# A change to a kernel

A Trainium2 kernel in raw Bass. Each change is traced through the code before it is run; then its result is given, and at the end why.

## The inputs

From the reference program:

~~~python
D_MODEL = 1024
BATCH = 1
SEQ = 256
DEPTH = 4
N_MIXERS = 3
N_LAYERS_A = (DEPTH + 2) // 3
N_LAYERS_B = (DEPTH + 1) // 3
N_LAYERS_C = DEPTH // 3
A_HEADS = 8
A_DK = 128
A_DV = 128
A_QK_W = A_HEADS * A_DK
A_V_W = A_HEADS * A_DV
A_CONV = 4
A_CHUNK = 64
A_IN_W = 2 * A_QK_W + 2 * A_V_W + 2 * A_HEADS
B_DH = 64
B_HEADS = D_MODEL // (2 * B_DH)
B_BLOCK = 128
REL_BUCKETS = 32
REL_MAX_DIST = 128
C_CHUNK = 128
C_HALF = 2 * D_MODEL
C_GROUPS = 8
C_GW = C_HALF // C_GROUPS
N_EXPERTS = 16
N_GROUPS = 4
EXPERTS_PER_GROUP = N_EXPERTS // N_GROUPS
TOP_K = 2
D_EXPERT = 512
DN_ALPHA = (2 * DEPTH) ** 0.25
DN_BETA = (8 * DEPTH) ** -0.25
EPS = 1e-5
kernel_name = "hybrid_deltanet_diffattn_gmlp_groupmoe"
_drawn_inputs = setup_inputs
def setup_inputs(seed: int = 0) -> dict:
    key = jax.random.key(seed)
    ks = iter(jax.random.split(key, 40))
    f32 = jnp.float32
    def nrm(shape, scale):
        return jax.random.normal(next(ks), shape, f32) * scale
    def gain(shape):
        return 1.0 + nrm(shape, 0.02)
    nA, nB, nC = N_LAYERS_A, N_LAYERS_B, N_LAYERS_C
    a_decay = jax.random.uniform(next(ks), (nA, A_HEADS), f32, 1.0, 16.0)
    dt = jnp.exp(jax.random.uniform(next(ks), (nA, A_HEADS), f32, math.log(1e-3), math.log(1e-1)))
    return {
        "x": nrm((BATCH, SEQ, D_MODEL), 1.0),
        "ln_mix_g": gain((DEPTH, D_MODEL)),
        "ln_mix_b": nrm((DEPTH, D_MODEL), 0.02),
        "ln_ffn_g": gain((DEPTH, D_MODEL)),
        "ln_ffn_b": nrm((DEPTH, D_MODEL), 0.02),
        "a_w_in": nrm((nA, D_MODEL, A_IN_W), D_MODEL ** -0.5),
        "a_conv": nrm((nA, A_CONV, 2 * A_QK_W + A_V_W), A_CONV ** -0.5),
        "a_a_log": jnp.log(a_decay),
        "a_dt_bias": dt + jnp.log(-jnp.expm1(-dt)),
        "a_norm_g": gain((nA, A_DV)),
        "a_w_out": nrm((nA, A_V_W, D_MODEL), A_V_W ** -0.5 * DN_BETA),
        "b_w_in": nrm((nB, D_MODEL, 3 * D_MODEL), D_MODEL ** -0.5),
        "b_lambda": nrm((nB, 4, B_DH), 0.1),
        "b_norm_g": gain((nB, 2 * B_DH)),
        "b_w_out": nrm((nB, D_MODEL, D_MODEL), D_MODEL ** -0.5 * DN_BETA),
        "rel_bias": nrm((REL_BUCKETS, B_HEADS), 0.2),
        "c_w_in": nrm((nC, D_MODEL, 2 * C_HALF), D_MODEL ** -0.5),
        "c_ln_g": gain((nC, C_HALF)),
        "c_ln_b": nrm((nC, C_HALF), 0.02),
        "c_w_s": nrm((nC, C_GROUPS, C_CHUNK, C_CHUNK), C_CHUNK ** -0.5),
        "c_b_s": gain((nC, C_GROUPS, C_CHUNK)),
        "c_w_out": nrm((nC, C_HALF, D_MODEL), C_HALF ** -0.5 * DN_BETA),
        "w_router": nrm((D_MODEL, N_EXPERTS), D_MODEL ** -0.5),
        "router_bias": nrm((N_EXPERTS,), 0.01),
        "e_w1": nrm((DEPTH, N_EXPERTS, D_MODEL, D_EXPERT), D_MODEL ** -0.5),
        "e_w3": nrm((DEPTH, N_EXPERTS, D_MODEL, D_EXPERT), D_MODEL ** -0.5),
        "e_w2": nrm((DEPTH, N_EXPERTS, D_EXPERT, D_MODEL), D_EXPERT ** -0.5 * DN_BETA),
    }
def setup_inputs(seed=0):
    import zlib
    import numpy as np
    out = dict(_drawn_inputs(seed))
    spreads = {}
    factors = {'a_norm_g': 2.977, 'b_norm_g': 3.091, 'c_ln_g': 21.365, 'c_ln_b': 46.419, 'c_b_s': 14.085}
    for name, (base, spread) in spreads.items():
        noise = np.random.default_rng([zlib.crc32(name.encode()), seed]).standard_normal(out[name].shape)
        drawn = base * np.exp(spread * noise) if base else spread * noise
        out[name] = __import__('jax').numpy.asarray(drawn.astype(out[name].dtype))
    for name, factor in factors.items():
        out[name] = (out[name] * factor).astype(out[name].dtype)
    return out
~~~

## The kernel

This version passes the check below. Parts that the changes do not touch are left out, as marked.

~~~python
import math
from contextlib import ExitStack
import concourse.bass as bass
from concourse import mybir
F32 = mybir.dt.float32
ACT = mybir.ActivationFunctionType
ALU = mybir.AluOpType
AX = mybir.AxisListType.X
P = 128
D = 1024
SEQ = 256
TT = SEQ // P
KC = D // P
# ... lines 14 to 16 left out
E = 16
# ... lines 18 to 22 left out
EPS = 1e-5
# ... lines 24 to 39 left out
Q = 32
# ... lines 41 to 62 left out
        for tt in range(TT):
# ... lines 64 to 175 left out
def place_units(units):
# ... lines 177 to 184 left out
    for src, last in units:
# ... lines 186 to 192 left out
        for slot, after in free + [(EARLY, None), (LATE, None)]:
            put((i,) + waiting.pop(0), None, slot, after)
        free = []
        for p in range(E // 2):
            for step, part in enumerate(((0, 1), (2, 3), None, (4,), (5,))):
                if part is None:
# ... lines 199 to 207 left out
def trunk(nc, w, out, kinds=ALL_KINDS, with_moe=True):
    at, units = plan(kinds, with_moe, w)
    loads, where = place_units(units)
    n_layers = len(kinds)
    with ExitStack() as ctx:
        def sb(name, shape):
            return ctx.enter_context(nc.sbuf_tensor(name, shape, F32))
        def sem(name):
            return ctx.enter_context(nc.semaphore(name))
        ring = [sb(f"ring{s}", [P, 8, 512]) for s in range(SLOTS)]
        early_slot = sb("early_slot", [P, UNIT])
        H = sb("H", [P, TT, D])
# ... lines 220 to 256 left out
        epsc = sb("epsc", [P, 2])
        warm = sb("warm", [P, 1])
        stats = sb("stats", [P, TT, 24])
        mv = sb("mv", [P, TT, 2])
        rs = sb("rs", [P, 4, TT])
# ... lines 262 to 267 left out
        before = sb("before", [P, 2, 8 + E])
# ... lines 269 to 297 left out
        def rows_of(c):
            return slice(CHUNK * c, CHUNK * c + CHUNK)
# ... lines 300 to 322 left out
        XH = view(0, TT, D)
# ... lines 324 to 339 left out
        bank = [ctx.enter_context(nc.psum_tensor(f"bank{b}", [P, 512], F32)) for b in range(8)]
        filled = [sem(f"filled{b}") for b in range(8)]
        drained = [sem(f"drained{b}") for b in range(8)]
# ... lines 343 to 347 left out
        x_ready = [sem(f"x_ready{tt}") for tt in range(TT)]
        first_in = [sem(f"first_in{c}") for c in range(4)]
        rows_in = sem("rows_in")
        rows_scaled = sem("rows_scaled")
        rel_out = sem("rel_out")
# ... lines 353 to 360 stand in the diff
        sel_ready = sem("sel_ready")
        spread_set = sem("spread_set")
        spots_ready = sem("spots_ready")
        rows_out = sem("rows_out")
        rows_back = sem("rows_back")
        selb_step = sem("selb_step")
        silu_h = sem("silu_h")
# ... lines 368 to 409 left out
        class Chain:
            def __init__(self, eng, s):
                self.eng, self.s, self.n = eng, s, 0
            def then(self, ins):
                ins.then_inc(self.s, 1)
                self.n += 1
            def wait(self):
                self.eng.wait_ge(self.s, self.n)
            def link(self, ins):
                self.then(ins)
                self.wait()
        def wait_data(eng, *key):
            b, n = at[key]
            eng.wait_ge(filled[b], n + 1)
            return bank[b]
        def wait_copy(eng, *key):
            b, n = at[key]
            eng.wait_ge(drained[b], n + 1)
        def reads(j, tt, c, hg):
            return 6 * j + 2 * (2 * tt + c - 1) + hg + 1
        def emptied(ins, *key):
            ins.then_inc(drained[at[key][0]], 1)
# ... lines 432 to 436 left out
        def _(sp):
            def load(s, src):
                sp.dma_start(ring[s][:, :, :], src).then_inc(slot_in[s], 16)
            def load_expert(s, i, p, q, skip=()):
                if q < 4:
                    e, m = p * 2 + q // 2, 4 * (q % 2)
                    flat_slot = [x[:, c * 2048:(c + 1) * 2048] for x in pieces[s] for c in range(2 // len(pieces[s]))]
                    parts = [(flat_slot[n], w[name][i, e].rearrange("(p m) n -> p m n", p=P)[:, m:m + 4, :]) for n, name in enumerate(("e_w1", "e_w3"))]
                else:
                    src = w["e_w2"][i, p * 2 + q % 2].rearrange("(p m) n -> p m n", p=P)
                    share = 4 // len(pieces[s])
                    parts = [(piece, src[:, c * share:(c + 1) * share, :]) for c, piece in enumerate(pieces[s])]
                for c, (piece, src) in enumerate(parts):
# ... lines 450 to 469 left out
            for tt in range(TT):
                sp.dma_start(H[:, tt, :], w["x"][0, tt * P:(tt + 1) * P, :]).then_inc(x_ready[tt], 16)
            brought = 0
            halves_key = {key[0]: key for key, src, slot, after in loads if slot == HALVES and after[0] == "gathered"}
            for key, src, slot, after in loads:
                if key == 1:
                    sp.wait_ge(rows_for_cols, N_ROWS)
                if after is not None and after[0] == "moe" and after[1] == brought:
# ... lines 478 to 481 left out
                if after is not None:
# ... lines 483 to 486 left out
                if src is None and slot == HALVES and after[0] == "gathered":
                    load_expert(slot, *key, (1,))
                elif src is None:
                    load_expert(slot, *key)
                    if slot == LATE and after is None:
# ... lines 492 to 494 left out
                elif key == 0:
                    for c in range(4):
                        cs = slice(c * P, (c + 1) * P)
# ... lines 498 to 500 left out
            for tt in range(TT):
                sp.wait_ge(h_ready, 2 * (2 * n_layers - (0 if with_moe else n_layers)) + tt + 1)
                sp.dma_start(out[0, tt * P:(tt + 1) * P, :], H[:, tt, :]).then_inc(out_done, 16)
            sp.wait_ge(out_done, 16 * TT)
        phases = []
        for i in range(n_layers):
            phases.append((2 * i + 1, 1, i))
            if with_moe:
                phases.append((2 * i + 2, 0, i))
        last_phase = phases[-1][0]
# ... lines 511 to 513 left out
        def _(pool):
# ... lines 515 to 518 left out
            pool.memset(epsc[:, 0:1], EPS).then_inc(consts_set, 1)
            pool.memset(epsc[:, 1:2], L2EPS).then_inc(consts_set, 1)
            for k in range(KC):
                wait_data(pool, "ht", 0, k)
            for tt in range(TT):
                pool.tensor_scalar(H[:, tt, :], H[:, tt, :], ALPHA, None, ALU.mult).then_inc(h_ready, 1)
            ph = 0
            def residual(phase, which, i):
                nonlocal ph
                ph += 1
                pool.wait_ge(rows_in, 32 * ph)
                if phase == last_phase:
                    return
                own.then(pool.tensor_scalar(gB[:, :], gB[:, :], ALPHA, None, ALU.mult))
                pool.tensor_scalar(bB[:, :], bB[:, :], ALPHA, None, ALU.mult).then_inc(rows_scaled, 1)
                if which and with_moe:
                    pool.wait_ge(spots_ready, i + 1)
                    for n in range(2):
                        for tt in range(TT):
                            pool.indirect_dma_start(choice_rows, bass.IndirectOffsetOnAxis(ap=spots[:, n * TT + tt:n * TT + tt + 1], axis=0),
                                                    XH[:, tt, :], None).then_inc(rows_out, 16)
                    return
                pool.wait_ge(rows_scaled, ph)
                own.wait()
                if not which:
                    for k in range(KC):
                        wait_data(pool, "ht", phase, k)
                else:
                    pool.wait_ge(xhat_ready, 6 * i + 4)
                for tt in range(TT):
                    if which:
                        own.then(pool.tensor_tensor(H[:, tt, :].rearrange("t (p k) -> t k p", k=KC), XH[:, tt, :].rearrange("t (k p) -> t k p", k=KC),
                                                    gB[:, :].rearrange("t (p k) -> t k p", k=KC), ALU.mult))
                    else:
                        own.then(pool.tensor_tensor(H[:, tt, :], H[:, tt, :], gB[:, :], ALU.mult))
                own.wait()
                for tt in range(TT):
                    pool.tensor_tensor(H[:, tt, :], H[:, tt, :], bB[:, :], ALU.add).then_inc(h_ready, 1)
# ... lines 557 to 606 left out
            for i, kind in enumerate(kinds):
# ... lines 608 to 611 left out
                if with_moe:
                    residual(2 * i + 2, 0, i)
        @block.scalar
        def _(act):
# ... lines 616 to 625 left out
            for dst, src in rows:
                act.dma_start(dst, src).then_inc(rows_for_cols, 16)
# ... lines 628 to 639 left out
            for dst, src in small:
                act.dma_start(dst, src).then_inc(params_in, 16)
            act.wait_ge(consts_set, 5)
            act.dma_start(rel33[0:REL_BUCKETS, :], w["rel_bias"]).then_inc(params_in, 16)
            def ht_chunks(phase):
                for k in range(0, KC, 2):
                    ps = wait_data(act, "ht", phase, k)
                    c = (0 if phase % 2 else 2) * 32 + (phase - 1) // 2 * 8 + k
                    emptied(a(HT[:, k, :], ps[:, 0:SEQ], ACT.Identity, scale=lncols[:, c:c + 1],
                              bias=lncols[:, c + 32:c + 33]), "ht", phase, k)
# ... lines 650 to 664 stand in the diff
                a(ssq[:, 2, tt, :], ssq[:, 0, tt, :], ACT.Sqrt, bias=epsc[:, 0:1], scale=1.0 / P).then_inc(rms_ready, 1)
            def heads_out_T(i, tt, dst):
                ps = wait_data(act, "oT", i, tt, 0)
                emptied(a(dst(tt)[:, 0:4, :], wide(ps[:, :]), ACT.Copy), "oT", i, tt, 0)
            def delta(i, j, nn):
                def rates():
# ... lines 671 to 674 left out
                    own.link(a(abr[:, 4, :, :], abr[:, 3, :, :], ACT.Exp, scale=-1.0))
                    own.then(a(abr[:, 5, :, :], abr[:, 1, :, :], ACT.Exp, scale=-1.0))
                    own.then(a(abr[:, 4, :, :], abr[:, 4, :, :], ACT.Ln, bias=1.0))
                    a(gsc[:, 7, 0, :], alog[:, j, :], ACT.Exp).then_inc(ab_exp, 1)
# ... lines 679 to 682 left out
                def silu(c):
                    wait_copy(act, "conv", i, c)
                    dst = (qT, kT)[c // 8][:, c % 8, :]
                    a(dst, cv[c % 4], ACT.Silu).then_inc(silu_qkv, 1)
                def tap(c):
                    ps = wait_data(act, "conv", i, c)
                    if c < 16:
                        if c >= 4:
                            act.wait_ge(silu_qkv, 18 * j + c - 3)
                        dst = cv[c % 4]
                    else:
                        dst = vT[:, c - 16, :]
                    a(dst, ps[:, 0:SEQ], ACT.Copy, scale=convcols[:, j, 72 + c:73 + c]).then_inc(tap_ready, 1)
# ... lines 696 to 703 left out
                for c in range(16, 24):
# ... lines 705 to 709 left out
                    emptied(a(lnr[n % 2], ps[:, :], ACT.Ln, bias=epsc[:, 1:2]), "ss", i, n)
                    wait_copy(act, "ss", i, n)
                    a(lnr[n % 2], lnr[n % 2], ACT.Exp, scale=-0.5).then_inc(rnorm, 1)
# ... lines 713 to 720 left out
                own.then(a(gsc[:, 4, :, :], gsc[:, 0, :, :], ACT.Exp))
                a(gsc[:, 5, :, :], gsc[:, 3, :, :], ACT.Exp).then_inc(gexp, 1)
                for tt in range(TT):
                    for hg in range(2):
# ... lines 725 to 727 left out
                        a(half(EGB, hg), wide(ps[:, :]), ACT.Exp).then_inc(egb_ready, 1)
                    for hg in range(2):
                        wait_copy(act, "GB", i, tt, hg)
                        for h in range(4 * hg, 4 * hg + 4):
                            ins = a(DT[tt][:, h, :], DT[tt][:, h, :], ACT.Exp, bias=gsc[:, 2, tt, h:h + 1])
                        ins.then_inc(decay, 1)
                    for hg in range(2):
                        for key, dst in (("Ktok", Ktok), ("Vtok", Vtok)):
                            ps = wait_data(act, key, i, tt, hg)
                            emptied(a(half(dst[tt], hg), wide(ps[:, :]), ACT.Copy), key, i, tt, hg)
# ... lines 738 to 740 left out
                def inverse(tt):
                    for lv in range(1, LEVELS):
# ... lines 743 to 749 left out
                        if lv < LEVELS - 1:
                            for h in (2 * lv - 2, 2 * lv - 1):
                                ins = a(kd[tt][:, h, :], Ktok[tt][:, h, :], ACT.Copy, scale=gsc[:, 5, tt, h:h + 1])
# ... lines 753 to 760 left out
                def state(tt):
                    for c in range(2):
# ... lines 763 to 765 left out
                        emptied(a(NW[c], chunked(ps[:, :]), ACT.Copy, scale=-1.0), "W", i, tt, c)
# ... lines 767 to 778 left out
                def scale_state(tt, c):
                    before = (0, 0) if c else (0, 1)
                    for hg in range(2):
                        act.wait_ge(state_read, reads(j, tt, c, hg))
                        wait_copy(act, "su", i, *before, hg)
                        for h in range(4 * hg, 4 * hg + 4):
                            ins = a(S[:, h, :], S[:, h, :], ACT.Copy, scale=egl[:, tt, h, c:c + 1])
# ... lines 786 to 791 left out
            def attention(i, j):
                if j == 0:
                    act.wait_ge(lam_dot, 1)
                    a(lm[:, 2:4], lm[:, 0:2], ACT.Exp).then_inc(lam_exp, 1)
                for c in range(16):
                    ps = wait_data(act, "qkT", i, c)
                    emptied(a((bq, bk)[c // 8][:, c % 8, :], ps[:, 0:SEQ], ACT.Copy, scale=0.125 if c < 8 else 1.0), "qkT", i, c)
                def v_in(tt, nh):
                    emptied(a(Vb[:, tt, nh * 512:(nh + 1) * 512], wait_data(act, "v", i, tt, nh)[:, :], ACT.Copy), "v", i, tt, nh)
                for h in range(HEADS + 2):
                    if h < HEADS:
                        act.wait_ge(nmax, HEADS * j + h + 1)
                        for m in range(2):
                            a(L[h % 2][:, m, 0:P], L[h % 2][:, m, 0:P], ACT.Exp, bias=sm[:, h, m:m + 1], accum_out=sm[:, h, 4 + m:5 + m])
                            ins = a(L[h % 2][:, m, P:TOEP], L[h % 2][:, m, P:TOEP], ACT.Exp, bias=sm[:, h, 2 + m:3 + m], accum_out=sm[:, h, 6 + m:7 + m])
# ... lines 807 to 817 left out
            def gmlp(i, j):
                for k in range(KC):
                    wait_data(act, "ht", 2 * i, k)
                act.dma_start(gC, bcast(w["c_ln_g"][j], 2048)).then_inc(cpar_in, 16)
                act.dma_start(bC, bcast(w["c_ln_b"][j], 2048)).then_inc(cpar_in, 16)
                act.dma_start(ws, w["c_w_s"][j].rearrange("g t s -> t g s")).then_inc(cpar_in, 16)
                for u in (4, 5, 6, 7, 0, 1, 2, 3):
                    for tt in range(TT):
# ... lines 826 to 833 stand in the diff
            def rows_load(phase, which, i):
                if phase == 1:
                    act.wait_ge(rel_out, 16)
                else:
                    act.wait_ge(h_ready, 2 * phase)
                if not which:
# ... lines 840 to 842 left out
                act.dma_start(gB[:, :], bcast(w[g][i], D)).then_inc(rows_in, 16)
                act.dma_start(bB[:, :], bcast(w[b][i], D)).then_inc(rows_in, 16)
            def toeplitz():
                act.wait_ge(rel_out, 16)
                act.dma_start(flip, w["consts"][:, C_FLIP:C_ALL]).then_inc(toep_in, 16)
                for lo, n, off in ((0, P, P), (P, SEQ, 0)):
# ... lines 849 to 855 stand in the diff
                first = at[("moe", i)]
                def pair(it, lead):
                    more = GATHER_STEPS if lead else 0
                    counted = [act.value_load(counts[0:1, bass.ds(it * 2 + j, 1)], min_val=0, max_val=SEQ) for j in range(2)]
                    def turned(j):
                        b = 2 + j
                        act.wait_ge(filled[b], it * 3 + (first[b] + 2))
                        a(hT[j], bank[b][:, SEQ:].rearrange("p (m c) -> p m c", m=4), ACT.Copy).then_inc(drained[b], 1)
                    for j in range(2):
# ... lines 865 to 868 left out
                        a(sil[j][CAP:, :], bank[b][0:CAP, :], ACT.Silu).then_inc(silu_h, 1)
                        with act.If(counted[j] > CAP):
                            with act.Fori(1, PASSES) as n:
                                with act.If(counted[j] > n * Q + Q):
                                    b0 = act.snap(steps_done)
                                    act.wait_ge(baton, b0 + (more + 2))
                                    a(m_sil[CAP:, 0:SEQ], bank[5][0:CAP, 0:SEQ], ACT.Silu).then_inc(baton, 1)
                                    act.wait_ge(baton, b0 + (more + 5))
                                    a(m_turned[:, 0:SEQ + P], bank[6][:, 0:SEQ + P], ACT.Copy).then_inc(baton, 1)
                                    act.wait_ge(baton, b0 + (more + 7))
                                    a(m_y, bank[7][:, :], ACT.Copy).then_inc(baton, 1)
                                    act.reg_add(steps_done, steps_done, PASS_STEPS + more)
                    for j in range(2):
                        if lead or j:
                            turned(j)
                        if lead and j == 0:
                            for k in range(1, KC, 2):
# ... lines 886 to 889 left out
                                emptied(a(xc[:, k, 0:2 * SEQ], ps[:, :], ACT.Identity, scale=lncols[:, c:c + 1], bias=lncols[:, c + 32:c + 33]), "cg", i, k)
                    for j in range(2):
                        b = 2 + j
                        act.wait_ge(filled[b], it * 3 + (first[b] + 3))
                        for nh in range(2):
                            ins = a(y_[CAP * j:CAP * (j + 1), nh * 512:(nh + 1) * 512], bank[b][nh * CAP:(nh + 1) * CAP, :], ACT.Copy)
                        ins.then_inc(drained[b], 1)
# ... lines 897 to 903 left out
            for i, kind in enumerate(kinds):
# ... lines 905 to 909 left out
                    attention(i, j)
                    for tt in range(TT):
                        heads_root(nn, tt)
                        heads_out_T(i, tt, lambda n: bOT[:, :, n * P:(n + 1) * P])
                    nn += 1
# ... lines 915 to 927 stand in the diff
                    ht_chunks(2 * i + 2)
        @block.vector
        def _(dve):
            v = nc.vector
            own = Chain(dve, v_chain)
            def ht_chunks(phase):
                for k in range(0 if phase == 0 else 1, KC, 1 if phase == 0 else 2):
                    ps = wait_data(dve, "ht", phase, k)
                    if phase == 0:
                        emptied(v.tensor_copy(HT[:, k, :], ps[:, 0:SEQ]), "ht", phase, k)
                    else:
# ... lines 939 to 960 stand in the diff
            def rstd(blocks):
                aggregate((0, 1), blocks)
                root((0, 1))
            def normalise(phase, tt):
                for kh in range(2):
                    dst = src = H[:, tt, kh * 512:(kh + 1) * 512]
                    ready = xhat_ready
                    if phase % 2:
                        dst = XH[:, tt, kh * 512:(kh + 1) * 512].rearrange("t (k p) -> t k p", p=P)
                        src = H[:, tt, :].rearrange("t (p k) -> t k p", k=KC)[:, 4 * kh:4 * kh + 4, :]
                    elif tt:
                        src, ready = bank[6 + kh][:, :], drained[6 + kh]
                    v.tensor_scalar(dst, src, mv[:, tt, 0:1], rs[:, 3, tt:tt + 1], ALU.subtract, ALU.mult).then_inc(ready, 1)
            def layer_norm(phase):
                i = phase // 2 - 1
                first = at[("moe", i)]
                def bank_stats(tt, nh):
                    b = 4 + 2 * tt + nh
                    dve.wait_ge(filled[b], first[b] + E // 2)
                    if tt == 0:
                        dve.wait_ge(drained[b], first[b] + E // 2 - 1)
                        sl = H[:, 0, nh * 512:(nh + 1) * 512]
                        v.tensor_tensor(sl, bank[b][:, :], sl, ALU.add).then_inc(drained[b], 1)
                        dve.wait_ge(drained[b], first[b] + E // 2)
                        block_stats(H, 0, nh)
                    else:
                        own.then(v.bn_stats(stats[:, tt, 6 * nh:6 * nh + 6], bank[b][:, :]))
# ... lines 988 to 994 left out
                if phase == last_phase:
                    dve.wait_ge(rows_in, 32 * len(phases))
                    for tt in range(TT):
                        if tt:
                            root((tt,))
                        for nh in range(2):
                            c = slice(nh * 512, (nh + 1) * 512)
                            src = bank[6 + nh][:, :] if tt else H[:, tt, c]
                            own.then(v.scalar_tensor_tensor(H[:, tt, c], src, mv[:, tt, 0:1], gB[:, c], ALU.subtract, ALU.mult))
                        own.wait()
                        v.scalar_tensor_tensor(H[:, tt, :], H[:, tt, :], rs[:, 3, tt:tt + 1], bB[:, :], ALU.mult, ALU.add).then_inc(h_ready, 1)
# ... lines 1006 to 1009 left out
            def add_mixed(i, out_T):
                for tt in range(TT):
                    for nh in range(2):
                        ps = wait_data(dve, "y", i, tt, nh)
                        sl = H[:, tt, nh * 512:(nh + 1) * 512]
                        emptied(v.tensor_tensor(sl, ps[:, :], sl, ALU.add), "y", i, tt, nh)
                        wait_copy(dve, "y", i, tt, nh)
                        block_stats(H, tt, nh)
                        if out_T is not None and (tt, nh) == (0, 0):
# ... lines 1019 to 1023 left out
            def heads_squares(O_, X2, tt):
                own.wait()
                own.then(v.tensor_tensor(X2, O_(tt), O_(tt), ALU.mult))
            def heads_sums(X2, tt):
                own.wait()
                v.tensor_reduce(ssq[:, 0, tt, :], X2, AX, ALU.add).then_inc(ss_ready, 1)
            def heads_gain(O_, gain, tt):
                own.then(v.tensor_tensor(O_(tt), O_(tt), gain(tt), ALU.mult))
            def heads_scale(nn, O_, scale, tt):
                dve.wait_ge(rms_ready, 2 * nn + tt + 1)
                own.link(v.reciprocal(ssq[:, 1, tt, :], ssq[:, 2, tt, :]))
                own.link(v.tensor_scalar(ssq[:, 3, tt, :], ssq[:, 1, tt, :], scale, None, ALU.mult))
                v.tensor_tensor(O_(tt), O_(tt), ssq[:, 3, tt, :].unsqueeze(2).to_broadcast([P, HEADS, P]), ALU.mult).then_inc(o_ready, 1)
            def heads_out_T(i, tt, dst):
                ps = wait_data(dve, "oT", i, tt, 1)
                emptied(v.tensor_copy(dst(tt)[:, 4:8, :], wide(ps[:, :])), "oT", i, tt, 1)
            def delta(i, j, nn):
                def rates():
# ... lines 1042 to 1048 left out
                    own.then(v.reciprocal(gsc[:, 6, :, :], abr[:, 5, :, :]))
# ... lines 1050 to 1052 left out
                def conv(c):
                    ps = wait_data(dve, "conv", i, c)
                    dve.wait_ge(tap_ready, 24 * j + c + 1)
                    dst = cv[c % 4] if c < 16 else vT[:, c - 16, :]
                    for back in (1, 2, 3):
                        col = 24 * (3 - back) + c
                        ins = v.scalar_tensor_tensor(dst[:, back:SEQ], ps[:, 0:SEQ - back], convcols[:, j, col:col + 1],
                                                     dst[:, back:SEQ], ALU.mult, ALU.add)
# ... lines 1061 to 1063 left out
                def normed(n):
                    dve.wait_ge(rnorm, 8 * j + n + 1)
                    dst = (qT if n < 4 else kT)[:, 2 * (n % 4):2 * (n % 4) + 2, :]
                    sc = float(P) ** -0.5 if n < 4 else 1.0
                    v.scalar_tensor_tensor(dst, dst, sc, lnr[n % 2].rearrange("p (a b) -> p a b", a=2), ALU.mult, ALU.mult).then_inc(qk_normed, 1)
# ... lines 1069 to 1076 left out
                own.then(v.tensor_copy(gsc[:, 0:2, :, :], ps[:, 0:32].rearrange("p (k t h) -> p k t h", k=2, t=TT)))
                own.wait()
# ... lines 1079 to 1083 left out
                for tt in range(TT):
                    for hg in range(2):
                        hs = slice(4 * hg, 4 * hg + 4)
# ... lines 1087 to 1094 left out
                    every = slice(0, HEADS)
# ... lines 1096 to 1112 left out
                def inverse(tt):
# ... lines 1114 to 1134 left out
                    for hg in range(2):
                        wait_copy(dve, "R", i, tt, LEVELS - 1, hg)
                        v.tensor_tensor(half(X, hg), half(X, hg), beta(6, tt, slice(4 * hg, 4 * hg + 4)), ALU.mult).then_inc(scaled_rows, 1)
                    for hg in range(2):
                        ps = wait_data(dve, "XF", i, tt, hg)
                        v.tensor_tensor(half(Tig, hg), chunked(ps[:, 0:256]), beta(4, tt, slice(4 * hg, 4 * hg + 4)), ALU.mult).then_inc(tig_ready, 1)
# ... lines 1141 to 1169 left out
                own.wait()
# ... lines 1171 to 1210 left out
            def gmlp(i, j):
# ... lines 1212 to 1221 left out
                for tt in range(TT):
                    own.link(v.scalar_tensor_tensor(v_[:, tt, :], v_[:, tt, :], mv[:, tt, 0:1], gC, ALU.subtract, ALU.mult))
                    v.scalar_tensor_tensor(v_[:, tt, :], v_[:, tt, :], rs[:, 3, tt:tt + 1], bC, ALU.mult, ALU.add).then_inc(v_ln, 1)
# ... lines 1225 to 1235 left out
            def route(i):
# ... lines 1237 to 1242 left out
                def ranks(x, sets, outp):
# ... lines 1244 to 1251 left out
                    own.wait()
# ... lines 1253 to 1271 left out
            def experts(i, nres):
# ... lines 1273 to 1288 left out
                def pair_x_shift(g):
                    sl = x_[:, 4 * g:4 * g + 4, :]
                    v.tensor_tensor(sl, sl, lncols[:, b_col + 4 * g:b_col + 4 * g + 4].unsqueeze(2).to_broadcast([P, 4, 2 * CAP]),
                                    ALU.add).then_inc(drained[g], 1)
# ... lines 1293 to 1299 left out
                own.wait()
                for n in range(4):
                    src, dst = before[:, n % 2, :], before[:, 1 - n % 2, :]
# ... lines 1303 to 1322 left out
                for n in range(1, PASSES):
                    own.then(v.tensor_scalar(m_place[:, :, n * (E + 2):n * (E + 2) + E], place[:, :, 0:E], -1.0 * Q * (n + 1), None, ALU.add))
                own.wait()
                def update_h():
                    dve.wait_ge(spread_set, i + 1)
                    dve.wait_ge(rows_scaled, 2 * i + 1)
                    for tt in range(TT):
                        own.then(v.tensor_tensor(H[:, tt, :].rearrange("t (p k) -> t k p", k=KC), XH[:, tt, :].rearrange("t (k p) -> t k p", k=KC),
                                                 gB[:, :].rearrange("t (p k) -> t k p", k=KC), ALU.mult))
                    own.wait()
                    for tt in range(TT):
                        v.tensor_tensor(H[:, tt, :], H[:, tt, :], bB[:, :], ALU.add).then_inc(h_ready, 1)
                def scattered(s):
                    for b in range(4, 8):
                        dve.wait_ge(drained[b], s + first[b])
                        dve.wait_ge(filled[b], s + (first[b] + 1))
                        v.tensor_tensor(part(b), bank[b][:, :], part(b), ALU.add).then_inc(drained[b], 1)
                def pair(it, lead):
# ... lines 1341 to 1357 left out
                    def scatter_side():
# ... lines 1359 to 1362 left out
                        blocks = TT * P // Q
                        at_b = [spread[:, q, bass.ds(it * blocks, blocks)].unsqueeze(2).to_broadcast([P, blocks, Q]) for q in range(2)]
                        b3 = selb.rearrange("p (n c) -> p n c", c=Q)
                        v.tensor_tensor(b3, slot_no.unsqueeze(1).to_broadcast([P, blocks, Q]), at_b[0], ALU.is_equal).then_inc(selb_step, 1)
# ... lines 1367 to 1370 left out
                    for j in range(2):
# ... lines 1372 to 1378 left out
                        v.tensor_tensor(by_m(h_[j]), bank[b][CAP:, :], sil[j][CAP:, :], ALU.mult).then_inc(drained[b], 1)
# ... lines 1380 to 1385 left out
                        with dve.If(counted[j] > CAP):
                            with dve.Fori(1, PASSES) as n:
                                with dve.If(counted[j] > n * Q + Q):
# ... lines 1389 to 1391 left out
                                    if lead:
                                        dve.wait_ge(baton, b0 + 2)
                                        v.tensor_tensor(m_x, bank[4][:, 0:SEQ].rearrange("p (k c) -> p k c", k=KC), columns(g_col, Q), ALU.mult).then_inc(baton, 1)
# ... lines 1395 to 1397 left out
                                    v.tensor_tensor(by_m(m_h[:, 0:SEQ]), bank[5][CAP:, 0:SEQ], m_sil[CAP:, 0:SEQ], ALU.mult).then_inc(baton, 1)
                                    dve.wait_ge(h_ready, 2 * nres)
                                    dve.wait_ge(baton, b0 + (more + 9))
                                    for b in range(4, 8):
                                        ins = v.tensor_tensor(part(b), bank[b][:, :], part(b), ALU.add)
                                    ins.then_inc(baton, 1)
                                    dve.reg_add(steps_done, steps_done, PASS_STEPS + more)
                    if lead:
# ... lines 1406 to 1411 left out
                        own.then(v.memset(xc[:, :, 2 * SEQ:], 0.0))
                        own.wait()
# ... lines 1414 to 1424 left out
            own.then(v.memset(before[:, :, :], 0.0))
            own.then(v.memset(starts[:, :], 0))
# ... lines 1427 to 1438 left out
            for i, kind in enumerate(kinds):
# ... lines 1440 to 1444 left out
                elif kind == 1:
# ... lines 1446 to 1449 left out
                    for tt in range(TT):
# ... lines 1451 to 1453 left out
                        own.wait()
# ... lines 1455 to 1463 left out
                if 2 * i + 1 != last_phase:
                    ht_chunks(2 * i + 1)
                nres += 1
                if with_moe:
# ... lines 1468 to 1473 left out
        def _(pe):
            mm, tr = nc.tensor.matmul, nc.tensor.transpose
            unit_n = 0
            def fill(*key):
                b, n = at[key]
                if n:
                    pe.wait_ge(drained[b], n)
                return bank[b]
            def done(ins, *key):
                ins.then_inc(filled[at[key][0]], 1)
            def next_unit():
                nonlocal unit_n
# ... lines 1486 to 1488 left out
                unit_n += 1
                return ring[s]
            def ht_chunks(phase):
                if phase and phase % 2 == 0:
                    i = phase // 2 - 1
                    for tt, ks in ((0, range(6)), (1, range(6)), (0, (6, 7)), (1, (6, 7))):
                        for k in ks:
                            if tt == 0:
                                pe.wait_ge(xhat_ready, 6 * i + 5 + k // 4)
                                fill("ht", phase, k)
                            elif k % 4 == 0:
                                b = 6 + k // 4
                                pe.wait_ge(drained[b], at[("moe", i)][b] + E // 2)
                            ins = tr(bank[k][:, tt * P:(tt + 1) * P], H[:, tt, k * P:(k + 1) * P], ident)
                            if tt == TT - 1:
                                done(ins, "ht", phase, k)
                    return
                src = XH if phase % 2 else H
                pss = [fill("ht", phase, k) for k in range(KC)]
                for tt in range(TT):
                    if phase == 0:
                        pe.wait_ge(x_ready[tt], 16)
                    for k in range(KC):
                        if phase and k % 4 == 0:
                            pe.wait_ge(xhat_ready, 6 * (phase // 2) + 2 * tt + k // 4 + 1)
                        ins = tr(pss[k][:, tt * P:(tt + 1) * P], src[:, tt, k * P:(k + 1) * P], ident)
                        if tt == TT - 1:
                            done(ins, "ht", phase, k)
            def rows(dst, wt, n, phase=None):
                for k in range(KC):
                    if phase is not None:
                        wait_copy(pe, "ht", phase, k)
                    ins = mm(dst[:, 0:SEQ], wt[:, k, n * P:(n + 1) * P], HT[:, k, :], start=k == 0, stop=k == KC - 1)
                return ins
            def toks(dst, wt, tt, phase=None):
                for k in range(KC):
                    if phase is not None:
                        wait_copy(pe, "ht", phase, k)
                    ins = mm(dst[:, :], HT[:, k, tt * P:(tt + 1) * P], wt[:, k, :], start=k == 0, stop=k == KC - 1)
# ... lines 1528 to 1549 left out
            def delta(i, j, nn):
# ... lines 1551 to 1579 left out
                def prologue(tt):
                    ts = slice(tt * P, (tt + 1) * P)
# ... lines 1582 to 1587 left out
                    for key, right in (("kk", kT), ("qk", qT)):
                        ps = fill(key, i, tt)
                        for h in range(HEADS):
                            for c in range(2):
                                cs = slice(tt * P + CHUNK * c, tt * P + CHUNK * (c + 1))
# ... lines 1593 to 1595 left out
                    for hg in range(2):
                        for key, src in (("Ktok", kT), ("Vtok", vT)):
                            ps = fill(key, i, tt, hg)
                            for h in range(4 * hg, 4 * hg + 4):
                                ins = tr(ps[:, (h % 4) * P:(h % 4 + 1) * P], src[:, h, ts], ident)
# ... lines 1601 to 1632 left out
                def state(tt):
# ... lines 1634 to 1653 left out
                    for c in range(2):
                        r = rows_of(c)
                        if (tt, c) != (0, 0):
                            for hg in range(2):
# ... lines 1658 to 1660 left out
                                for h in range(4 * hg, 4 * hg + 4):
                                    cs = slice(tt * P + CHUNK * c, tt * P + CHUNK * (c + 1))
# ... lines 1663 to 1679 left out
                    for hg in range(2):
# ... lines 1681 to 1683 left out
                        for h in range(4 * hg, 4 * hg + 4):
                            for c in range(2):
                                po = bank[at[("o", i, tt, c, hg)][0]]
# ... lines 1687 to 1790 left out
            def experts(i):
# ... lines 1792 to 1861 left out
                ready = (E // 2 + 1) * i
                pe.wait_ge(sel_ready, ready + 1)
# ... lines 1864 to 1867 left out
                def bring_h(tt):
                    for nh in range(2):
                        b = 4 + 2 * tt + nh
                        pe.wait_ge(drained[b], E // 2 - 1 + first[b])
                        mm(bank[b][:, :], ident, H[:, tt, nh * 512:(nh + 1) * 512], start=True, stop=False, skip_group_check=True)
                def scatter(s, last_wait=None, onto_h=()):
                    steps = pe.snap(steps_done)
                    pe.wait_ge(baton, steps)
                    pe.wait_ge(sel_ready, s + (ready + 2))
                    for b in (2, 3):
                        pe.wait_ge(drained[b], s * 3 + (first[b] + 3))
                    for tt in range(TT):
                        for nh in range(2):
                            b = 4 + 2 * tt + nh
                            pe.wait_ge(drained[b], s + first[b])
                            if b == 7 and last_wait is not None:
# ... lines 1884 to 1895 left out
                def pair(it, lead):
                    more = GATHER_STEPS if lead else 0
                    counted = [pe.value_load(counts[0:1, bass.ds(it * 2 + j, 1)], min_val=0, max_val=SEQ) for j in range(2)]
                    def free(b, n):
                        pe.wait_ge(drained[b], it * PAIR_TURNS[b] + (first[b] + n))
                    def pass_free(b, j):
                        if j and not lead:
                            pe.wait_ge(drained[b], it + first[b])
                        elif lead:
                            pe.wait_ge(drained[b], at[("cg", i, b - 4)][1])
                        else:
                            pe.wait_ge(drained[b], it + (first[b] - 1))
                    def second_half():
                        wait_copy(pe, "first", i, 1)
# ... lines 1910 to 2072 left out
~~~

## The check

Each version is built for the chip and then run in the instruction-level simulator with its race detector on. The run must end, and the outputs must be finite and agree with the reference within bounds. A version can fail by a data race, a semaphore race, a deadlock, NaN or inf, wrong values, a read of memory that it has not written, or a refusal by the build. The simulator fills memory that was never written with NaN and refuses most reads of bytes that still belong to an earlier tile.

## Change 1, to the kernel above

~~~diff
--- before.py
+++ after.py
@@ -353,8 +353,6 @@
         toep_in = sem("toep_in")
         cpar_in = sem("cpar_in")
         consts_set = sem("consts_set")
-        var_ready = sem("var_ready")
-        rstd_ready = sem("rstd_ready")
         xhat_ready = sem("xhat_ready")
         h_ready = sem("h_ready")
         mask_ready = sem("mask_ready")
@@ -650,15 +648,6 @@
             ln_count = 0
             def ahead(func):
                 own.link(a(warm[:, :], epsc[:, 0:1], func))
-            rsq = 0
-            def ln_rstd(parts=1):
-                nonlocal rsq
-                ahead(ACT.Sqrt)
-                for n in range(parts):
-                    ts = slice(n, n + 1) if parts == TT else slice(0, TT)
-                    rsq += 1
-                    act.wait_ge(var_ready, rsq)
-                    a(rs[:, 0, ts], mv[:, ts, 1], ACT.Sqrt, bias=epsc[:, 0:1]).then_inc(rstd_ready, 1)
             def heads_root(nn, tt):
                 ahead(ACT.Sqrt)
                 act.wait_ge(ss_ready, 2 * nn + tt + 1)
@@ -826,8 +815,6 @@
                         ps = wait_data(act, "z", i, u, tt)
                         dst = v_[:, tt, (u - 4) * 512:(u - 3) * 512] if u >= 4 else u_[:, tt, u * 512:(u + 1) * 512]
                         emptied(a(dst, ps[:, :], ACT.Gelu), "z", i, u, tt)
-                    if u == 7:
-                        ln_rstd()
                 for g in range(0, 8, 2):
                     ps = wait_data(act, "uT", i, g)
                     emptied(a(uT[:, 2 * g:2 * g + 2, :], ps[:, :].rearrange("p (a b) -> p a b", a=2), ACT.Copy), "uT", i, g)
@@ -849,7 +836,6 @@
                     act.dma_start(TBr.rearrange("p (h k) -> p h k", h=HEADS)[:, :, lo:lo + n],
                                   bass.AP(tensor=scratch.tensor, offset=off, ap=[[1, P], [TOEP, HEADS], [1, n]])).then_inc(toep_in, 16)
             def experts(i):
-                ahead(ACT.Exp)
                 emptied(a(logitT, wait_data(act, "rtq", i)[:, 0:SEQ], ACT.Copy), "rtq", i)
                 emptied(a(rt[:, 0, :], wait_data(act, "rt", i)[:, 0:TT * E], ACT.Exp, scale=-1.0), "rt", i)
                 wait_copy(act, "rank", i)
@@ -915,13 +901,13 @@
                 else:
                     gmlp(i, j)
                 rows_load(2 * i + 1, 1, i)
-                ln_rstd(TT)
+                if with_moe:
+                    ahead(ACT.Exp)
                 if 2 * i + 1 != last_phase:
                     ht_chunks(2 * i + 1)
                 if with_moe:
                     experts(i)
                     rows_load(2 * i + 2, 0, i)
-                    ln_rstd(TT)
                 if 1 in kinds[i + 1:i + 2]:
                     toeplitz()
                 if i < n_layers - 1:
@@ -939,22 +925,16 @@
                         c = (0 if phase % 2 else 2) * 32 + (phase - 1) // 2 * 8 + k
                         emptied(v.tensor_scalar(HT[:, k, :], ps[:, 0:SEQ], lncols[:, c:c + 1], lncols[:, c + 32:c + 33],
                                                 ALU.mult, ALU.add), "ht", phase, k)
-            rsq = 0
             def block_stats(X, tt, b):
                 own.then(v.bn_stats(stats[:, tt, 6 * b:6 * b + 6], X[:, tt, b * 512:(b + 1) * 512]))
             def aggregate(ts, blocks):
-                nonlocal rsq
                 own.wait()
                 for tt in ts:
-                    ins = v.bn_aggr(mv[:, tt, :], stats[:, tt, 0:6 * blocks])
-                    if tt != ts[-1]:
-                        own.then(ins)
-                rsq += 1
-                ins.then_inc(var_ready, 1)
+                    own.then(v.bn_aggr(mv[:, tt, :], stats[:, tt, 0:6 * blocks]))
             def root(ts):
-                dve.wait_ge(rstd_ready, rsq)
                 c = slice(ts[0], ts[-1] + 1)
-                own.link(v.reciprocal(rs[:, 0, c], rs[:, 0, c]))
+                own.wait()
+                own.link(v.tensor_scalar(rs[:, 0, c], mv[:, c, 1], EPS, -0.5, ALU.add, ALU.mult))
                 own.link(v.scalar_tensor_tensor(rs[:, 1, c], mv[:, c, 1], EPS, rs[:, 0, c], ALU.add, ALU.mult))
                 own.link(v.scalar_tensor_tensor(rs[:, 1, c], rs[:, 1, c], -0.5, rs[:, 0, c], ALU.mult, ALU.mult))
                 own.link(v.scalar_tensor_tensor(rs[:, 3, c], rs[:, 1, c], 1.5, rs[:, 0, c], ALU.add, ALU.mult))
~~~

### Trace

1. The diff, hunk by hunk.
 - The semaphores `var_ready` and `rstd_ready` go.
 - On ACT, `rsq` and `ln_rstd` go, and with them the Sqrt writes to `rs[:, 0, ts]` and the reads of `mv`.
 - In `gmlp`, the `ln_rstd()` call after `u == 7` goes.
 - In ACT `experts`, `ahead(ACT.Exp)` goes.
 - In the ACT layer loop, `ln_rstd(TT)` becomes `ahead(ACT.Exp)` under `with_moe`, and the second `ln_rstd(TT)` goes.
 - On DVE, `aggregate` puts every `bn_aggr` on `own`.
 - `root` waits on `own`, and `reciprocal` of `rs[:, 0, c]` becomes `tensor_scalar(rs[:, 0, c], mv[:, c, 1], EPS, -0.5, ALU.add, ALU.mult)`.

2. Semaphore removal. Do printed waits remain on the removed names? The uses shown are `act.wait_ge(var_ready, rsq)`, `then_inc(rstd_ready, 1)`, `dve.wait_ge(rstd_ready, rsq)` and `ins.then_inc(var_ready, 1)`. All four are deleted together, and both `rsq` counters go as well. No printed wait is left without its increment. Omitted lines cannot be examined.

3. Ordering of `mv`. For `aggregate((0, 1), blocks)`, `own.wait()` covers the `bn_stats`. Two `bn_aggr` follow, each with an increment of `v_chain`, so n rises by 2. `root` then opens with `own.wait()` before its first read of `mv`. For a call with a single `tt`, n rises by 1 and the same wait covers it. The Trainium skill (VectorE) says same-engine read-after-write needs a semaphore, and here one is present. Each further line of `root` is an `own.link`, so every intermediate in `rs` is waited for before it is read. The chain is sound.

4. Overwrites of `rs` and `mv`. The only printed ACT access to either was in `ln_rstd`, now gone, so both are DVE-only. The `normalise` instructions that read `rs[:, 3, ...]` increment `xhat_ready` or `drained`, not `own`. A later `root` writes after `own.wait()` on `bn_aggr` instructions issued behind them. The Trainium skill describes the VectorE queue as strict FIFO, so the wait on those later `bn_aggr` instructions covers the old reads. Nothing new opens here.

5. Operand legality. `rs[:, 0, c]` and `mv[:, c, 1]` are fp32 in SBUF, of shape [P, 1] or [P, 2]. EPS and -0.5 are immediates. `tensor_scalar` with two operations is already used with `ALU.mult, ALU.add`. The build has no reason in the printed lines to refuse it.

6. ACT instructions around the moved `ahead(ACT.Exp)`. It reads `epsc[:, 0:1]`, set behind `act.wait_ge(consts_set, 5)`, and writes `warm`, which only `ahead` uses, with a `link` after it. The function result is unused. Moving it changes table timing only.

7. Did `ln_rstd(TT)` hold back later ACT work? `rows_load(2 * i + 1, ...)` precedes the first call. Then `ht_chunks` waits for `filled` through `wait_data`. After the second call came `toeplitz()`, whose printed wait is only `rel_out`. ACT used to reach it after the MoE statistics, and now it can get there earlier. Whether `TBr` or `flip` share bytes with expert buffers is decided by view lines that are left out. This stays an open possibility without a printed overlap.

8. The arithmetic of `root`. Let v = var + EPS. Formerly rs0 = 1/sqrt(v), and the three later lines form a Newton step: rs1 = v·rs0, then rs1·(-0.5)·rs0, then rs3 = (rs1 + 1.5)·rs0. With rs0 = v^-0.5 that gives rs0 again. Does the new line supply v^-0.5? `ALU.add, ALU.mult` gives rs0 = -0.5·v. Then rs1 = -0.5·v², next rs1 = (-0.5·v²)(-0.5)(-0.5·v) = -0.125·v³, and rs3 = (1.5 - 0.125·v³)(-0.5·v). For v = 1 this is -0.6875, where 1 is required. The seed is not an inverse root.

9. Follow the magnitude through the phases. ALPHA is 8^0.25 = 1.68, so x of variance 1 enters the first residual with variance 2.83. The delta mixer adds roughly 0.5, from a gain near 2.98, a gated unit and the 0.42 output scale.
 - Phase 1, v = 3.4: v³ = 39, rs3 = (1.5 - 4.9)(-1.7) = 5.8. The normalised std is 1.84·5.8 = 10.7.
 - Phase 2: the residual alone has std 18, v ≈ 320 even without the expert output. rs3 ≈ 0.0625·v⁴ ≈ 6.6e8, and the output std is about 1.2e10.
 - Phase 3: residual std 2e10, v ≈ 4e20. rs1 = -0.5·v² ≈ -8e40, beyond fp32's 3.4e38, so it becomes -inf. rs3 becomes infinite, and `normalise` multiplies by it.

10. Is the overflow dependent on the estimate? A low token with v = 2.9 gives rs3 = 2.2, std 3.8 and a second v of at least 41. Then rs3 ≈ 1.8e5 and std ≈ 1.1e6, so the third v is about 3.6e12. There rs1 reaches about -6e36 after the second line, and the final product with -1.8e12 overflows. The low case reaches inf in phase 3 too, and five more phases follow. Inf times a zero or inf minus inf then gives NaN in matmuls.

11. Does anything fail before? Router logits after phase 1 have size near 10 to 45, and `Exp` with scale -1 stays below fp32's limit of about 88. Phase 2 values of 1e10 square to 1e20 in the statistics, still finite. All waits up to there are counts that do not depend on data, except the expert counts, which come from finite logits.

12. Weighing. The certain fault on every schedule is the seed `ALU.mult` in `root`. It first makes values wrong in phase 1, yet growth of about v⁴ per norm carries them past fp32 in layer 1, well before the output. A race through the earlier `toeplitz` is only possible and rests on omitted lines. The forecast is inf or NaN on the way, ahead of a finite mismatch.

Verdict before the run: it produces NaN or inf (chance of passing: 2 in 100).

### Result

The version produced NaN or inf.

~~~text
NonfiniteError: rs has 94 nonfinite elements, 73.4375%
~~~

## Trying a fix

Step 8 found the fault: `ALU.add, ALU.mult` seeds `root` with -0.5·v. The message's 94 elements are 73.4375% of 128, likely one column of `rs`, overflowing as step 9 describes. The repair must supply v to the power -0.5 on DVE.

~~~diff
--- before.py
+++ after.py
@@ -935,5 +935,5 @@
                 c = slice(ts[0], ts[-1] + 1)
                 own.wait()
-                own.link(v.tensor_scalar(rs[:, 0, c], mv[:, c, 1], EPS, -0.5, ALU.add, ALU.mult))
+                own.link(v.tensor_scalar(rs[:, 0, c], mv[:, c, 1], EPS, -0.5, ALU.add, ALU.pow))
                 own.link(v.scalar_tensor_tensor(rs[:, 1, c], mv[:, c, 1], EPS, rs[:, 0, c], ALU.add, ALU.mult))
                 own.link(v.scalar_tensor_tensor(rs[:, 1, c], rs[:, 1, c], -0.5, rs[:, 0, c], ALU.mult, ALU.mult))
~~~

With a power as second operation the seed is the inverse root, and the three following lines return it refined, so every norm has unit scale and nothing grows. Waits and shapes are unchanged. The new risks are a refusal of the power operation by the build, and an overlap behind the earlier `toeplitz()` in left-out views, which the NaN or inf result could have hidden. Both seem smaller than the chance of a pass. Chance of passing: 87 in 100.

The patched version was refused by the build.

~~~text
DOES NOT COMPILE: (TensorScalarPtr: I-3483)Source Kernel "kernel:"File "kernel.py",line 937 [INTERNAL_ERROR] [NCC_IXCG864] ISA check failed
 6# 0x00005555CCD3159B in bin/walrus_driver
[cut]
~~~

### A second try, on top of the first

The first cause stands, but its patch fell short: nothing was simulated. The build stops at line 937 with "ISA check failed" on a `TensorScalarPtr`; counted from the hunk headers, 937 is the `tensor_scalar` in `root`. Its operands, shapes and first operation are those change 1 compiled with; only `ALU.mult` became a power. So the DVE instruction, as emitted, may not carry that operation. The report's tail is cut. A repair can reach an inverse root on DVE with operations this kernel already builds. Halving s + v/s repeatedly, from s = (v + 1)/2, approaches the root of v from any positive v; `reciprocal` then gives the seed, and the three kept lines refine it. Placing this in `root` serves every norm, leaves ACT out, and touches only columns 0 and 1 of `rs`.

~~~diff
--- before.py
+++ after.py
@@ -935,5 +935,11 @@
                 c = slice(ts[0], ts[-1] + 1)
                 own.wait()
-                own.link(v.tensor_scalar(rs[:, 0, c], mv[:, c, 1], EPS, -0.5, ALU.add, ALU.pow))
+                own.link(v.tensor_scalar(rs[:, 0, c], mv[:, c, 1], 1.0 + EPS, 0.5, ALU.add, ALU.mult))
+                for step in range(8):
+                    own.link(v.reciprocal(rs[:, 1, c], rs[:, 0, c]))
+                    own.link(v.scalar_tensor_tensor(rs[:, 1, c], mv[:, c, 1], EPS, rs[:, 1, c], ALU.add, ALU.mult))
+                    own.link(v.tensor_tensor(rs[:, 1, c], rs[:, 1, c], rs[:, 0, c], ALU.add))
+                    own.link(v.tensor_scalar(rs[:, 0, c], rs[:, 1, c], 0.5, None, ALU.mult))
+                own.link(v.reciprocal(rs[:, 0, c], rs[:, 0, c]))
                 own.link(v.scalar_tensor_tensor(rs[:, 1, c], mv[:, c, 1], EPS, rs[:, 0, c], ALU.add, ALU.mult))
                 own.link(v.scalar_tensor_tensor(rs[:, 1, c], rs[:, 1, c], -0.5, rs[:, 0, c], ALU.mult, ALU.mult))
~~~

Eight halvings bring s within about 1e-4 of the root for v between 1e-4 and 1e4, and the kept lines square that error, so the norms should match the reference. Each added instruction is a `link`, so each read follows its write. The build has accepted these operations. Risks are a larger final count on `v_chain` and an overlap behind the earlier `toeplitz()`, which rests on left-out lines. Chance of passing: 87 in 100.

The patched version passed the check.

The run confirms that a seed built from halvings and `reciprocal` passes the check; the patched version was not run on a chip. The patch cures the fault and gives up no part of the change: ACT still takes no part in `root`. The count of eight is fixed, so a variance far outside the stated range would get a poorer seed. No run tested the moved `ahead(ACT.Exp)` or the earlier `toeplitz()` alone.

## Why change 1 failed

The deciding rule comes from the code: the last three lines of `root` are one Newton step, which refines an inverse square root and cannot make one from a seed that is not near v^-0.5. Before the change, ACT's Sqrt and the `reciprocal` behind it supplied that seed, ordered by `var_ready` and `rstd_ready`. No chip run is shown, but VectorE computes in fp32, so the failing lines should give wrong and then non-finite values there.

The trace in hindsight. Steps 8, 9 and 10 decided it, and their numbers recount correctly. The starting variances and the overflow in phase 3 are estimates; the message names no phase, and 34 of the 128 values were still finite. Step 11's logit range was also a guess. Step 7 left an overlap behind the earlier `toeplitz()` open; the patched version keeps that order and passed with finite values, so the check found no race there. Nor did it report one for step 4's reuse of `rs`.

To carry over. When a change replaces the seed of a Newton refinement, put the seed through the remaining lines with v = 1 and one larger v and compare the result with v^-0.5, then carry the result through the next norms to see whether it stays finite.
